# A change to a kernel

A Trainium2 kernel in Tile. Each change is traced through the code before it is run; then its result is given, and at the end why.

## The inputs

From the reference program:

~~~python
D_MODEL = 1024
BATCH = 1
SEQ = 512
DEPTH = 1
GRID_W = 64
CTX_LEN = 256
D_MIX = D_MODEL
HEAD_DIM = 64
D_NA = D_MIX // 2
D_RW = D_MIX - D_NA
H_NA = D_NA // HEAD_DIM
H_RW = D_RW // HEAD_DIM
NA_KH = 8
NA_KW = 16
NA_CB = 16
NA_CBW = 2 * NA_CB
RW_LORA_W = 64
RW_LORA_A = 64
RW_LORA_G = 128
N_DIR = 2
D_RW_IN = 3 * D_RW + N_DIR * (RW_LORA_W + RW_LORA_A) + RW_LORA_G
D_IN = 3 * D_NA + D_RW_IN
MOE_GROUPS = 4
MOE_PER_GROUP = 8
N_EXPERTS = MOE_GROUPS * MOE_PER_GROUP
MOE_TOPK = 2
D_EXPERT = 512
ROPE_THETA = 10000.0
NORM_EPS = 1e-6
RW_LN_EPS = 64e-5
NEG = -1e30
kernel_name = 'hymba_natten_rwkv7_hmoe_dit_block'
_drawn_inputs = setup_inputs
def setup_inputs(seed: int = 0) -> dict:
    key = jax.random.key(seed)
    ks = iter(jax.random.split(key, 40))
    f32 = jnp.float32
    nrm = lambda shape, s: jax.random.normal(next(ks), shape, f32) * s
    L, D = DEPTH, D_MODEL
    w0_base = jnp.tile(-6.0 + 5.0 * jnp.linspace(0.0, 1.0, HEAD_DIM, dtype=f32) ** 0.9, H_RW)
    return {
        'x': nrm((BATCH, SEQ, D), 1.0),
        'c': nrm((BATCH, D), 1.0),
        'ctx': nrm((BATCH, CTX_LEN, D), 1.0),
        'c_ctx': nrm((D,), 1.0),
        'w_mod': nrm((L, D, 6 * D), 0.5 * D ** -0.5),
        'b_mod': nrm((L, 6 * D), 0.02),
        'norm1_g': 1.0 + nrm((L, D), 0.02),
        'norm2_g': 1.0 + nrm((L, D), 0.02),
        'w_in': nrm((L, D, D_IN), D ** -0.5),
        'na_q_g': 1.0 + nrm((L, HEAD_DIM), 0.02),
        'na_k_g': 1.0 + nrm((L, HEAD_DIM), 0.02),
        'na_rpb': nrm((L, H_NA, 2 * NA_KH - 1, 2 * NA_KW - 1), 0.2),
        'rw_mu_prev': 0.5 * jax.random.uniform(next(ks), (L, D_RW_IN), f32),
        'rw_mu_next': 0.5 * jax.random.uniform(next(ks), (L, D_RW_IN), f32),
        'rw_w0': w0_base + nrm((L, N_DIR, D_RW), 0.1),
        'rw_w_up': nrm((L, N_DIR, RW_LORA_W, D_RW), 0.1),
        'rw_a0': nrm((L, N_DIR, D_RW), 0.1),
        'rw_a_up': nrm((L, N_DIR, RW_LORA_A, D_RW), RW_LORA_A ** -0.5),
        'rw_g_up': nrm((L, RW_LORA_G, D_RW), RW_LORA_G ** -0.5),
        'rw_k_k': 0.85 + nrm((L, D_RW), 0.02),
        'rw_k_a': 1.0 + nrm((L, D_RW), 0.02),
        'rw_r_k': nrm((L, H_RW, HEAD_DIM), 0.1),
        'rw_ln_g': 1.0 + nrm((L, D_RW), 0.02),
        'rw_ln_b': nrm((L, D_RW), 0.02),
        'w_out': nrm((L, D_MIX, D), D_MIX ** -0.5),
        'moe_wg': nrm((L, D, MOE_GROUPS), D ** -0.5),
        'moe_bg': nrm((L, MOE_GROUPS), 0.01),
        'moe_we': nrm((L, MOE_GROUPS, D, MOE_PER_GROUP), D ** -0.5),
        'moe_be': nrm((L, MOE_GROUPS, MOE_PER_GROUP), 0.01),
        'moe_w1': nrm((L, N_EXPERTS, D, D_EXPERT), D ** -0.5),
        'moe_w3': nrm((L, N_EXPERTS, D, D_EXPERT), D ** -0.5),
        'moe_w2': nrm((L, N_EXPERTS, D_EXPERT, D), D_EXPERT ** -0.5),
    }
def setup_inputs(seed=0):
    import zlib
    import numpy as np
    out = dict(_drawn_inputs(seed))
    spreads = {}
    factors = {'b_mod': 2.728,
     'norm1_g': 7.693,
     'norm2_g': 12.977,
     'na_q_g': 8.0,
     'na_k_g': 22.587,
     'na_rpb': 21.734,
     'rw_w_up': 4.942,
     'rw_a0': 8.0,
     'rw_k_k': 200.0,
     'rw_k_a': 200.0,
     'rw_ln_g': 200.0,
     'rw_ln_b': 200.0,
     'moe_bg': 33.839,
     'moe_be': 38.545}
    for name, (base, spread) in spreads.items():
        noise = np.random.default_rng([zlib.crc32(name.encode()), seed]).standard_normal(out[name].shape)
        drawn = base * np.exp(spread * noise) if base else spread * noise
        out[name] = __import__('jax').numpy.asarray(drawn.astype(out[name].dtype))
    for name, factor in factors.items():
        out[name] = (out[name] * factor).astype(out[name].dtype)
    return out
~~~

## The kernel

This version passes the check below. Parts that the changes do not touch are left out, as marked.

~~~python
import numpy as np
from contextlib import ExitStack
import concourse.bass as bass
import concourse.tile as tile
from concourse import mybir
from concourse._compat import with_exitstack
F32 = mybir.dt.float32
F32R = mybir.dt.float32r
I32 = mybir.dt.int32
BF16 = mybir.dt.bfloat16
AF = mybir.ActivationFunctionType
ALU = mybir.AluOpType
# ... lines 13 to 15 left out
D = 1024
# ... lines 17 to 77 left out
        kr, kc = k // 16 % 8, b0 + k // 128 * 16 + k % 16
        ok = (kc[None] >= cs[qc][:, None]) & (kc[None] < cs[qc][:, None] + 16)
        dr = np.broadcast_to(kr[None] - qr[:, None] + 7, ok.shape)
        dc = np.clip(kc[None] - qc[:, None], -15, 15) + 15
        out[:, :, ty] = np.where(ok[None], rpb[:, dr, dc], np.asarray(NEG, rpb.dtype))
    return out
P_N1, P_N2, P_BM, P_CC, P_MU, P_A0, P_KK, P_KA, P_QG, P_KG, P_RK, P_W0 = 0, 8, 16, 64, 80, 110, 118, 122, 126, 127, 128, 136
P_N = 144
RW_TILES = ['wd', 'ad'] + [f'{s}{p}' for p in range(4) for s in 'krv'] + ['gd']
RW_COLS = {'wd': 1536, 'ad': 1664, 'gd': 1792}
for _p in range(4):
    RW_COLS[f'r{_p}'] = 128 * _p
    RW_COLS[f'k{_p}'] = 512 + 128 * _p
    RW_COLS[f'v{_p}'] = 1024 + 128 * _p
def layout(i):
    col = lambda v: np.asarray(v).reshape(-1, 128).T
    o = {}
    o['x'] = np.asarray(i['x'])[0]
    o['ctx'] = np.asarray(i['ctx'])[0]
    prm = np.zeros((128, P_N), np.float32)
    prm[:, P_N1:P_N1 + 8] = col(i['norm1_g'][0])
    prm[:, P_N2:P_N2 + 8] = col(i['norm2_g'][0])
    prm[:, P_BM:P_BM + 48] = col(i['b_mod'][0])
    prm[:, P_CC:P_CC + 16] = np.stack([col(i['c'][0]), col(i['c_ctx'])], 2).reshape(128, 16)
    order = [RW_COLS[n] for n in RW_TILES]
    for s, nm in enumerate(('rw_mu_prev', 'rw_mu_next')):
        mu = np.asarray(i[nm][0])
        prm[:, P_MU + 15 * s:P_MU + 15 * s + 15] = np.stack([mu[a:a + 128] for a in order], 1)
    prm[:, P_A0:P_A0 + 8] = np.concatenate([col(i['rw_a0'][0][d]) for d in range(2)], 1)
    prm[:, P_W0:P_W0 + 8] = np.concatenate([col(i['rw_w0'][0][d]) for d in range(2)], 1)
    prm[:, P_KK:P_KK + 4] = col(i['rw_k_k'][0])
    prm[:, P_KA:P_KA + 4] = col(i['rw_k_a'][0])
    prm[:, P_QG] = np.tile(np.asarray(i['na_q_g'][0]), 2)
    prm[:, P_KG] = np.tile(np.asarray(i['na_k_g'][0]), 2)
    rk = np.asarray(i['rw_r_k'][0])
    for p in range(4):
        prm[:64, P_RK + 2 * p] = rk[2 * p]
        prm[64:, P_RK + 2 * p + 1] = rk[2 * p + 1]
    o['prm'] = prm
    o['cst'], o['ctb'] = const_pack()
    o['rope'] = rope_pack()
    wm = np.asarray(i['w_mod'][0])
    o['wmod1'] = wm[:, :2048].reshape(4, 2, 128, 2, 4, 256).transpose(4, 0, 2, 1, 3, 5)
    o['wmod2'] = wm[:, 2048:].reshape(4, 2, 128, 8, 512).transpose(3, 0, 2, 1, 4)
    o['b_mod'] = np.asarray(i['b_mod'][0]).reshape(6, 1024)
    w = np.asarray(i['w_in'][0])
    o['w_in'] = np.stack([w[:, 1536 + a:1664 + a].reshape(8, 128, 128).transpose(1, 0, 2) for a in order])
    o['w_na'] = np.stack([np.stack([w[:, 512 * a + 256 * g:512 * a + 256 * g + 256].reshape(8, 128, 256).transpose(1, 0, 2)
                                    for g in range(2)]) for a in range(3)])
    o['up'] = np.stack([np.asarray(i['rw_w_up'][0]), np.asarray(i['rw_a_up'][0])])
    o['gup'] = np.asarray(i['rw_g_up'][0])
    o['lngb'] = np.stack([np.asarray(i['rw_ln_g'][0]), np.asarray(i['rw_ln_b'][0])])
    o['bias'] = bias_layout(np.asarray(i['na_rpb'][0]))
    o['w_out'] = np.asarray(i['w_out'][0])
    we = np.asarray(i['moe_we'][0]).transpose(1, 0, 2).reshape(1024, 32)
    o['wge'] = np.ascontiguousarray(np.concatenate([np.asarray(i['moe_wg'][0]), we], 1).reshape(8, 128, 36).transpose(1, 0, 2))
    o['bge'] = np.concatenate([np.asarray(i['moe_bg'][0]), np.asarray(i['moe_be'][0]).reshape(32)])[None]
    it = np.arange(224)
    o['ovf'] = np.ascontiguousarray(np.broadcast_to(np.stack([it % 32, it // 32 * 64 + 64], 1).astype(np.float32), (128, 224, 2)))
    o['ovi'] = (it % 32).astype(np.int32)[None]
    for m in ('w1', 'w3'):
        o[m] = np.asarray(i['moe_' + m][0]).reshape(32, 4, 2, 128, 512).transpose(0, 1, 3, 2, 4)
    o['w2'] = np.asarray(i['moe_w2'][0]).reshape(32, 4, 128, 4, 256).transpose(0, 3, 2, 1, 4)
    return {k: np.ascontiguousarray(v) for k, v in o.items()}
FILL = (2.2, 2.2, 2.66)
PRE = 8
E1_ORD = ()
SCAN_ORD = ('vector',)
ORD_TO = 1
KP_AT = 2
END_ORD = ()
HT_DVE = (4, 6, 7)
START_FILL = (0, 12)
FILLS = ((17.23, 9.32, 4.14, 4.14, 4.14, 4.14, 6.22), (18.38, 11.82, 5.42, 6.16, 5.25, 5.25, 7.88), (8.48, 5.63, 2.27, 2.34, 2.28, 2.55, 4.14), (4, 3.13, 3, 2.72, 3.13, 3, 0.0))
END_FILL = (4, 2)
FIRST = ('k0', 'r0', 'v0')
ITEMS = (('k1', 'r1', 'v1', 'nk0'), ('k2', 'r2', 'v2', 'nq0', 'nv0'), ('k3', 'r3', 'v3'), ('nk1', 'gd', 'nq1', 'nv1'))
MODGAP = 3.43
H1 = (3, 2, 0)
UPE = lambda nc: nc.vector
# ... lines 158 to 165 stand in the diff
RING = (6, 15, 3, 4, 2, 2)
EARLY = 6
class Ordered:
    def __init__(s, owner, name, engine):
        s.owner, s.name, s.engine = owner, name, engine
    def __getattr__(s, op):
        f = getattr(s.engine, op)
        def call(*a, **k):
            i = f(*a, **k)
            return s.owner.tc.keep_in_program_order(i) if s.name in s.owner.ordered else i
        return call
class Engines:
    def __init__(s, owner, nc):
        s.nc = nc
        for n in ("vector", "scalar", "gpsimd", "sync"):
            setattr(s, n, Ordered(owner, n, getattr(nc, n)))
    def __getattr__(s, n):
        return getattr(s.nc, n)
class K:
    def __init__(s, ctx, tc, A, out, dbg=None):
        s.ordered = ()
        s.ctx, s.tc, s.nc, s.A, s.out = ctx, tc, Engines(s, tc.nc), A, out
        s.dbg = dbg or {}
        s.strict, s.filler, s.early, s.PO, s.fin = False, None, False, None, {}
    def dump(s, name, ap):
        if name in s.dbg:
            s.nc.sync.dma_start(s.dbg[name], ap)
    def mm(s, out, l, r, start=True, stop=True):
        i = s.nc.tensor.matmul(out, l, r, start=start, stop=stop)
        return s.tc.keep_in_program_order(i) if s.strict else i
    def tr(s, out, x, ident=None):
        i = s.nc.tensor.transpose(out, x, s.ident if ident is None else ident)
        return s.tc.keep_in_program_order(i) if s.strict else i
    def fill(s, us):
        while us > 0 and s.filler is not None:
            c = next(s.filler, None)
            if c is None:
                s.filler = None
                return
            us -= c
    def pin(s, i):
        return s.tc.keep_in_program_order(i)
    def steps(s, n):
        for _ in range(n):
            next(s.filler)
    def ps(s, shape=(128, 512), tag='g', name='pg'):
        pool, bufs = s.banks[tag]
        return pool.tile(list(shape), F32, name=name, tag=tag, bufs=bufs)
    def psum_pool(s, name, **tags):
        es = ExitStack()
        pool = es.enter_context(s.tc.tile_pool(name=name, bufs=1, space=PSUM, reuse_waits="tile"))
        for t, n in tags.items():
            s.banks[t] = (pool, n)
        return es
    def act(s, out, in_, f=AF.Copy, **k):
        return s.nc.scalar.activation(out, in_, f, **k)
    def rsqrt(s, y, v, t):
        ve = s.nc.vector
        ve.tensor_scalar(t.bitcast(I32), v.bitcast(I32), 1, None, op0=ALU.logical_shift_right)
        ve.tensor_scalar(y.bitcast(I32), t.bitcast(I32), -1.0, float(0x5f3759df), op0=ALU.mult, op1=ALU.add)
        for _ in range(3):
            ve.tensor_tensor(t, v, y, ALU.mult)
            ve.scalar_tensor_tensor(t, t, -0.5, y, op0=ALU.mult, op1=ALU.mult)
            ve.scalar_tensor_tensor(y, t, 1.5, y, op0=ALU.add, op1=ALU.mult)
    def split_mm(s, out, lh, ll, rh, rl, start, stop):
        s.mm(out, lh, rh, start, False)
        s.mm(out, lh, rl, False, False)
        s.mm(out, ll, rh, False, stop)
    def run(s):
        tc, nc, ctx = s.tc, s.nc, s.ctx
        L = s.L = ctx.enter_context(tc.tile_pool(name="keep", bufs=1, side="left"))
        s.dram = ctx.enter_context(tc.tile_pool(name="dram", bufs=1, space=DRAM))
        s.banks = {}
        ctx.enter_context(s.psum_pool("psi", ip=2, nt=1, rm=1))
        s.BE = ExitStack()
        B = s.B = s.BE.enter_context(tc.tile_pool(name="before", bufs=1, side="right", reuse_waits="tile"))
        s.cst = L.tile([128, C_N], F32, name="cst")
        s.ctb = B.tile([128, B_N], F32, name="ctb")
        s.prm = B.tile([128, P_N], F32, name="prm")
        nc.sync.dma_start(s.prm, s.A['prm'])
# ... lines 246 to 297 left out
    def norm1(s):
        tc, nc = s.tc, s.nc
        with tc.tile_pool(name="p0", bufs=1, side="right", reuse_waits="tile") as P0:
# ... lines 301 to 316 left out
            for i in range(6):
# ... lines 318 to 320 left out
                nc.vector.tensor_scalar(st[:, 0:1], st[:, 0:1], 1.0 / D, EPS, op0=ALU.mult, op1=ALU.add)
# ... lines 322 to 324 left out
            s.strict = True
# ... lines 326 to 345 left out
            s.strict = False
    def mod_rows(s, P0, j, wm):
        pm = s.ps(tag='sv', name="pm")
# ... lines 349 to 366 left out
    def norm_turn(s, xs, j):
        pc = s.ps(tag='ip' if j % 2 else 'rm', name="ptc")
        out = []
        for k in range(2):
            f = slice(256 * j + 128 * k, 256 * j + 128 * k + 128)
# ... lines 372 to 442 left out
        s.after = s.v_turn(int(nm[1]), v)
# ... lines 444 to 474 left out
    def rwkv_prep(s):
        tc, nc, L, PA = s.tc, s.nc, s.L, s.PA
        with tc.tile_pool(name="pb", bufs=1, side="right", reuse_waits="tile") as PB:
            s.PB = PB
            s.strict = True
            s.ordered = E1_ORD
# ... lines 481 to 486 left out
            s.all(s.rw_tile('ad', ad))
# ... lines 488 to 498 left out
            s.all(s.other_prep(FIRST))
# ... lines 500 to 503 left out
            s.last = s.filler
            s.fill(LAST)
            s.solve_c(3, s.solve_b(old))
            s.strict = False
            s.ordered = ()
# ... lines 509 to 520 left out
    def low_rank(s, n, x):
        out = []
        for d in range(2):
            t = s.PB.tile([128, TOK], F32R, name=f"{n}{d}")
            h, l = slice(64 * d, 64 * d + 64), slice(64 - 64 * d, 128 - 64 * d)
# ... lines 526 to 529 left out
    def up_load(s, p):
# ... lines 531 to 537 left out
        for d in range(2):
            h = slice(64 * d, 64 * d + 64)
            UPE(nc).tensor_tensor(s.upl[h], raw[h, :, d], s.uph[h, :, d].bitcast(F32), ALU.subtract)
    def rw_pair(s, p, old):
# ... lines 542 to 572 left out
        for n in range(2, 7):
# ... lines 574 to 580 left out
            if n == 6 and p == 3:
                s.all(s.mods)
# ... lines 583 to 597 left out
    def decay(s, p, d, hf):
        nc, PB = s.nc, s.PB
        h = slice(64 * d, 64 * d + 64)
        tk = slice(384 * hf, 384 * hf + 384)
# ... lines 602 to 611 left out
        w = slice(None, None, 1 - 2 * d)
# ... lines 613 to 616 left out
    def decayed(s, p, d, hf, af, k, r, kk):
# ... lines 618 to 620 left out
        tk, c0 = slice(384 * hf, 384 * hf + 384), 6 * hf
# ... lines 622 to 645 left out
    def coupling(s, d, hf, AR, BK, NO):
# ... lines 647 to 649 left out
        for c in range(6):
            for q in range(4):
                rr, o = slice(64 * (q // 2), 64 * (q // 2) + 64), 32 * (q % 2)
# ... lines 653 to 655 left out
        u = slice(12 * d + c0, 12 * d + c0 + 6)
# ... lines 657 to 677 left out
    LO, HI = [slice(64 * h, 64 * h + 32) for h in range(2)], [slice(64 * h + 32, 64 * h + 64) for h in range(2)]
    def solve_b(s, old):
# ... lines 680 to 684 left out
        for q in range(4):
            rr, o = slice(32 * q, 32 * q + 32), 32 * (q % 2)
            for d in range(2):
                u = slice(12 * d, 12 * d + 12)
# ... lines 689 to 726 left out
    def na(s, x, g):
# ... lines 728 to 730 left out
        for c in range(4):
            wh, wl = [t.rearrange("p (k f) -> p k f", k=2) for t in s.weights()]
            for k in range(2):
                kt = 2 * c + k
                for t in range(nt):
                    tk = slice(128 * t, 128 * t + 128)
# ... lines 737 to 761 left out
        s.after = s.na_turn(x, g, raw)
# ... lines 763 to 827 left out
    def scan_and_attention(s, A):
# ... lines 829 to 846 left out
        s.strict = True
        s.ordered = SCAN_ORD
# ... lines 849 to 853 left out
        for j in range(12):
            s.scan_step(j)
            if j == ORD_TO:
                s.ordered = ()
# ... lines 858 to 866 left out
        s.ordered = END_ORD
# ... lines 868 to 870 left out
        s.ordered = ()
    def other_work(s, A, PNs):
        nc = s.nc
        yield from s.last
        A.close()
        pool = lambda es, n: es.enter_context(s.tc.tile_pool(name=n, bufs=1, side="left", reuse_waits="tile"))
        s.X1 = pool(s.ctx, "x1")
        s.x1 = s.X1.tile([128, 4, 1024], F32, name="x1")
# ... lines 879 to 904 left out
    def all(s, gen):
        for _ in gen:
            pass
    def chunk(s, j, d):
        return (j + 8 if j < 4 else j - 4) if d == 0 else 11 - j
    def scan_load(s, j):
        nc, PC = s.nc, s.PC
        hs = [slice(64 * h, 64 * h + 64) for h in range(2)]
# ... lines 913 to 959 left out
    def scan_step(s, j):
# ... lines 961 to 965 left out
        hs = [slice(64 * h, 64 * h + 64) for h in range(2)]
        col = lambda d, p: slice(256 * d + 64 * p, 256 * d + 64 * p + 64)
# ... lines 968 to 1004 left out
        if lat:
            po = s.ps(tag='sp', name="po")
            k, side = (cs[0], 0) if cs[0] < 4 else (cs[1], 1)
            oh = [slice(64 * (d ^ side), 64 * (d ^ side) + 64) for d in range(2)]
# ... lines 1009 to 1061 left out
    def finish_b(s, i):
# ... lines 1063 to 1067 left out
        tk = slice(128 * i, 128 * i + 128)
# ... lines 1069 to 1117 left out
    def att_score(s, u, h, S):
# ... lines 1119 to 1122 left out
        rr = slice(64 * h, 64 * h + 64)
# ... lines 1124 to 1162 left out
    COLS = [slice(512 * hd, 512 * hd + 512) for hd in range(2)]
    def out_setup(s, PO):
# ... lines 1165 to 1175 left out
        for i in (3, 2, 1, 0):
            for h, c in enumerate((i, 7 - i)):
                nc.sync.dma_start(s.x1[64 * h:64 * h + 64, i], s.A['x'][64 * c:64 * c + 64])
# ... lines 1179 to 1218 left out
    def proj_na(s):
# ... lines 1220 to 1223 left out
        for n, (kt, hd) in enumerate(todo):
# ... lines 1225 to 1228 left out
            for i in (3, 2, 1, 0):
                t = slice(128 * i, 128 * i + 128)
# ... lines 1231 to 1235 left out
    def residual(s, i, hd, acc):
        x = s.x1[:, i, s.COLS[hd]]
        s.nc.vector.tensor_tensor(x, acc, x, ALU.add)
    def proj_rw(s, tiles, accs):
        h, l = s.mixb
        for n in range(8):
            kt, hd = n // 2, n % 2
            for i, acc in zip(tiles, accs):
                t = slice(128 * i, 128 * i + 128)
# ... lines 1245 to 1248 left out
    def out_end(s, PCs):
# ... lines 1250 to 1275 left out
        s.ordered = OUT_ORD
# ... lines 1277 to 1282 left out
                s.norm2(1, xt, 0)
                s.some(h, 2)
        s.all(s.best(2))
        h = s.halves(2)
        s.some(h, 2)
        s.norm2(0, xt, 1)
        oh = s.route_a()
        lt = s.logits(xt)
        begun = s.begun = [s.ps((128, 2, 256), tag=g, name="pga") for g in ('rm', 'nt')]
        early = [(b, z, i) for b in range(4) for i in (3, 2) for z in range(2)]
        for b, z, i in early[:EARLY]:
            s.gather_tiles(begun[b], oh, b, z, (i,))
        s.some(h, 2)
        s.logits_end((1, 0), lt)
        begun += [s.ps((128, 2, 256), tag='g', name="pga") for _ in range(2)]
        for b, z, i in early[EARLY:]:
            s.gather_tiles(begun[b], oh, b, z, (i,))
        s.mod5 = [s.ps(tag='m', name="mod5") for _ in range(2)]
        for m, c in zip(s.mod5, s.COLS):
            s.mm(m, s.cst[0:1, C_IOTA:C_IOTA + 1].to_broadcast([1, 128]), s.grow[:, c])
        s.strict = False
    def norm2(s, i, xt, z, tag='m'):
        nc, PO = s.nc, s.PO
        st = PO.tile([128, 4], F32, name="st2", bufs=2)
        jk = PO.tile([128, 512], BF16, name="jk2", bufs=2)
        x = s.x1[:, i]
        for b in range(2):
            c = s.COLS[b]
            pt = s.ps(tag=tag, name="pt2")
            for k in range(4):
                s.tr(pt[:, 128 * k:128 * k + 128], x[:, 512 * b + 128 * k:512 * b + 128 * k + 128])
            o = xt[:, 4 * b:4 * b + 4, 128 * z:128 * z + 128]
            p4 = pt.rearrange("p (a b) -> p a b", b=128)
            if b:
                nc.vector.tensor_copy(o, p4)
            else:
                s.act(o, p4)
            s.act(jk, x[:, c], AF.Square, accum_out=st[:, b:b + 1])
        nc.vector.tensor_tensor(st[:, 1:2], st[:, 0:1], st[:, 1:2], ALU.add)
        nc.vector.tensor_scalar(st[:, 1:2], st[:, 1:2], 1.0 / D, EPS, op0=ALU.mult, op1=ALU.add)
        s.rsqrt(s.rs2[:, i:i + 1], st[:, 1:2], st[:, 3:4])
    def halves(s, i, room=None):
        rs = s.rs2[:, i:i + 1]
        s.act(s.xh[i], s.x1[:, i], AF.Copy, scale=rs)
        for c in s.COLS:
            yield
            xn = room[:, c] if room is not None else s.PR.tile([128, 512], F32, name="xn")
            s.act(xn, s.x1[:, i, c], AF.Copy, scale=rs)
            s.pin(s.nc.gpsimd.tensor_tensor(s.xl[i][:, c], xn, s.xh[i][:, c].bitcast(F32), ALU.subtract))
    def logits(s, xt, tag='g'):
        pl = s.ps((128, 256), tag=tag, name="plg")
        for kt in range(KT):
            g = 64 * (kt % 2)
            s.mm(pl[g:g + 64, :], s.wgs[:, kt], xt[:, kt], kt < 2, kt >= KT - 2)
        lt = s.PO.tile([128, 256], F32, name="lt", bufs=2)
        s.act(lt, pl)
        return lt
    def logits_end(s, two, lt, tag='g'):
        pt = s.ps((128, 2, 36), tag=tag, name="plt")
        for z, i in enumerate(two):
            s.mm(pt[:, z], lt[:, 128 * z:128 * z + 128], s.sum2)
            s.nc.vector.scalar_tensor_tensor(s.lg[:, i], pt[:, z], s.rs2[:, i:i + 1], s.browb, op0=ALU.mult, op1=ALU.add)
    def moe_phase(s):
        tc, nc = s.tc, s.nc
        with ExitStack() as es:
            s.nload, s.todo = 0, iter(())
            s.POs.close()
            ring = lambda n, side: es.enter_context(tc.tile_pool(name=n, bufs=1, side=side, reuse_waits="tile"))
            w4, w0, w2 = ring("wt4", "left"), ring("wt0", "left"), ring("wt2", "left")
            PX = ring("px", "left")
            for n, x in (("xl", s.xl), ("xh", s.xh)):
                x[0:2] = [PX.tile([128, 1024], F32R, name=f"{n}{i}") for i in range(2)]
            s.by_token = PX.tile([128, 4, 128], F32, name="byt")
            s.pp, s.cw = s.by_token[:, :, 0:32], s.by_token[:, :, 32:64]
            m5 = PX.tile([128, 1024], F32, name="m5")
            w3 = ring("wt3", "left")
            PM = ring("pm", "left")
            s.strict = True
            nc.gpsimd.memset(s.by_token[:, :, 96:128], 0.0)
            s.sel = PM.tile([128, 64], F32R, name="sel")
# ... lines 1363 to 1369 stand in the diff
                s.some(h, n)
            s.pin(nc.gpsimd.tensor_copy(s.cw[:, 2:4], s.cwr))
            best = s.best(0, h0)
            next(best)
            s.dump('lg', s.lg)
            s.dump('x1', s.x1)
            s.route_b()
            for i in (1, 0):
                s.pin(s.slots(OH[:, i], s.pp[:, i, 0:4]))
            s.all(best)
            s.ordered = ()
            s.route_c()
            for i in (3, 2):
                s.pin(s.slots(OH[:, i], s.pp[:, i, 0:4]))
            s.dump('pp', s.pp)
            s.dump('cw', s.cw)
# ... lines 1386 to 1392 stand in the diff
            s.mod5 = [m5[:, c] for c in s.COLS]
            nc.gpsimd.tensor_copy(s.by_token[:, :, 64:96], s.cw)
# ... lines 1395 to 1401 stand in the diff
        big = [128, m, n]
        it = s.nio[:, None, 0:n].to_broadcast(big)
        bc = lambda t: t[:, :, None].to_broadcast(big)
        nc.vector.tensor_reduce(mx, x, AX.X, ALU.max)
        yield
        c = PO.tile(big, F32, name=pre + "c")
        nc.vector.tensor_tensor(c, x, bc(mx), ALU.is_equal)
        yield
        nc.vector.tensor_tensor(c, c, it, ALU.mult)
        yield
        ix = PO.tile([128, m], F32, name=pre + "i")
        nc.vector.tensor_reduce(ix, c, AX.X, ALU.min)
        yield
        nc.vector.tensor_tensor(oh, it, bc(ix), ALU.is_equal)
        yield
    def best(s, i0, more=()):
        nc, PO = s.nc, s.PR
        T = lambda n, *sh: PO.tile([128, *sh], F32, name=n)
        lg = s.lg[:, i0:i0 + 2]
        g, e = lg[:, :, 0:4], PO.tile([128, 8, 8], F32, name="el", tag="el")
        nc.vector.tensor_copy(e.rearrange("p (i g) e -> p i (g e)", g=4), lg[:, :, 4:36])
        ohg, gm = T("ohg", 2, 4), T("gm", 2)
        oh1, m1, oh2, m2 = T("oh1", 8, 8), T("m1", 8), T("oh2", 8, 8), T("m2", 8)
        es = T("es", 8, 8)
        t4, z, pg = T("t4", 2, 4), T("z", 2), T("pg", 2)
        def group():
            yield from s.first_max(PO, ohg, g, gm, 2, 4, "g")
            nc.vector.tensor_tensor(t4, g, gm[:, :, None].to_broadcast([128, 2, 4]), ALU.subtract)
            s.act(t4, t4, AF.Exp)
            yield
            nc.vector.tensor_reduce(z, t4, AX.X, ALU.add)
            yield
            nc.vector.reciprocal(pg, z)
            yield
            nc.vector.tensor_tensor(t4, ohg, pg[:, :, None].to_broadcast([128, 2, 4]), ALU.mult)
            yield
        other = group()
        for _ in s.first_max(PO, oh1, e, m1, 8, 8, "a"):
            next(other, None)
        nc.vector.scalar_tensor_tensor(es, oh1, NEG, e, op0=ALU.mult, op1=ALU.add)
        for _ in s.first_max(PO, oh2, es, m2, 8, 8, "b"):
            next(other, None)
        s.all(other)
        f8 = lambda t: t.rearrange("p i g -> p (i g)")
        b8 = lambda t: t[:, :, None].to_broadcast([128, 8, 8])
        nc.vector.tensor_tensor(es, oh1, oh2, ALU.add)
        nc.vector.tensor_tensor(s.chosen[:, i0 + 1:i0 + 3].rearrange("p i (g e) -> p (i g) e", e=8), es, b8(f8(ohg)), ALU.mult)
        yield
        ex, w1, w2 = T("ex", 8), T("w1", 8), T("w2", 8)
        nc.vector.tensor_tensor(ex, m2, m1, ALU.subtract)
        s.act(ex, ex, AF.Exp)
        s.all(more)
        nc.vector.tensor_scalar(w1, ex, 1.0, None, op0=ALU.add)
        nc.vector.reciprocal(w1, w1)
        nc.vector.tensor_tensor(w1, w1, f8(t4), ALU.mult)
        nc.vector.tensor_tensor(w2, w1, ex, ALU.mult)
        nc.vector.tensor_tensor(oh1, oh1, b8(w1), ALU.mult)
        nc.vector.tensor_tensor(oh2, oh2, b8(w2), ALU.mult)
        cw, oh1, oh2 = [x.rearrange(f, g=4, e=8) for x, f in (((s.cwr if i0 else s.cw[:, 0:2]), "p i (g e) -> p i g e"),
                                                           (oh1, "p (i g) e -> p i g e"), (oh2, "p (i g) e -> p i g e"))]
        nc.vector.tensor_tensor(cw, oh1, oh2, ALU.add)
    def route_a(s):
        A = s.chosen
        pp = s.place2 = s.ps((128, 2, 32), tag='ip', name="ppos")
        s.mm(pp, s.tsb[:, 0:128], A[:, 3:5], True, False)
        s.mm(pp[:, 0], s.tsb[:, 128:256], A[:, 4], False, True)
        s.places = s.ps((128, 3, 32), tag='ip', name="ppos")
        for i in (4, 3):
            s.mm(s.places, s.tsb[:, 128:256], A[:, i:i + 1].to_broadcast([128, 3, 32]), i == 4, False)
        p2 = s.PR.tile([128, 2, 32], F32, name="pp2t", tag="el")
        s.nc.vector.scalar_tensor_tensor(p2, pp, 1.0, A[:, 3:5], op0=ALU.add, op1=ALU.mult)
        oh = s.PR.tile([128, 2, 4, 64], F32R, name="oh2t")
        for i in (1, 0):
            s.slots(oh[:, i], p2[:, i, 0:4])
        return [None, None, oh[:, 0], oh[:, 1]]
    def route_b(s):
        A, pp = s.chosen, s.places
        s.mm(pp, s.tsb[:, 0:128], A[:, 0:3], False, False)
        s.mm(pp[:, 0:2], s.tsb[:, 128:256], A[:, 2:3].to_broadcast([128, 2, 32]), False, False)
        s.mm(pp[:, 0], s.tsb[:, 128:256], A[:, 1], False, True)
        s.pin(s.nc.vector.scalar_tensor_tensor(s.pp[:, 0:2], pp[:, 1:3], 1.0, A[:, 1:3], op0=ALU.add, op1=ALU.mult))
    def route_c(s):
        s.pin(s.nc.vector.scalar_tensor_tensor(s.pp[:, 2:4], s.place2, 1.0, s.chosen[:, 3:5], op0=ALU.add, op1=ALU.mult))
    def counts(s, PM):
        nc = s.nc
        cnt = PM.tile([128, 512], F32, name="hid")[:, 0:33]
        nc.vector.tensor_copy(cnt[:, 0:32], s.places[:, 0])
        nc.vector.tensor_reduce(cnt[:, 32:33], cnt[:, 0:32], AX.X, ALU.max)
        s.cmax = s.L.tile([1, 1], mybir.dt.int32, name="cmax")
        nc.vector.tensor_copy(s.cmax, cnt[0:1, 32:33])
        s.pin(nc.gpsimd.dma_start(s.cntd, cnt[0:1, 0:32]))
    def wload2(s, e, m, b):
        two = []
        for h in range(2):
            n = s.nload % sum(RING)
            s.nload += 1
            r = next(r for r in range(len(RING)) if n < sum(RING[:r + 1]))
            src = s.A[m][e + h, b]
            t = s.rings[r].tile(list(src.shape), F32, name=f"wt{r}", tag=f"wt{n}")
            s.pin(s.nc.sync.dma_start(t.rearrange("p k f -> p (k f)"), src.rearrange("p k f -> p (k f)")))
# ... lines 1502 to 1515 stand in the diff
    def gather_tiles(s, pg, OH, b, z, tiles):
        c = slice(256 * b + 128 * z, 256 * b + 128 * z + 128)
        for i in tiles:
            r = OH[i].rearrange("p e n -> p (e n)")
            s.mm(pg[:, z], s.xh[i][:, c], r, i == 3 and z == 0, False)
            s.mm(pg[:, z], s.xl[i][:, c], r, False, i == 0 and z == 1)
    def gather(s, OH, HS, begun=None):
        nc = s.nc
        for b in range(4):
            pg = begun[b] if begun else s.ps((128, 2, 256), tag='gm'[b % 2], name="pga")
            for z in range(2):
                s.gather_tiles(pg, [OH[:, i] for i in range(4)], b, z, (1, 0) if begun else (3, 2, 1, 0))
                if z == 0:
                    yield
            for z in range(2):
# ... lines 1531 to 1538 stand in the diff
        p = s.ps(name="ptb")
        for i in range(4):
            s.tr(p[:, 128 * i:128 * i + 128], s.by_token[:, i])
        s.act(s.table, p)
        nc.vector.tensor_tensor(s.table[64:96], p[64:96], s.table[64:96].bitcast(F32), ALU.subtract)
# ... lines 1544 to 1557 stand in the diff
                ws = s.wload2(e, m, b)
                for k in range(2):
                    kt = 2 * b + k
                    for h in range(2):
                        s.mm(ph[hs[h], :], HS[:, kt, hs[h]], ws[h][:, k], kt == 0, kt == KT - 1)
            hh.append(ph)
        ws = [s.wload2(e, 'w2', b) for b in range(4)]
        hid = PM.tile([128, 512], F32, name="hid")
        s.act(hid, hh[0], AF.Silu)
        nc.vector.tensor_tensor(hid, hid, hh[1], ALU.mult)
        s.some(s.todo, 4)
        pt = s.ps(tag='nt', name="pth")
        for f in range(4):
            s.tr(pt[:, 128 * f:128 * f + 128], hid[:, 128 * f:128 * f + 128])
        hT = PM.tile([128, 512], F32, name="hid").rearrange("p (a b) -> p a b", a=4)
# ... lines 1573 to 1578 stand in the diff
            c = slice(c0, c0 + n)
            d = slice(c0 % 512, c0 % 512 + n)
            py = s.ps((128, n), tag=('ip', 'ip', 'rm', 'nt')[z], name="py")
            for a in range(c0, c0 + n, 256):
                for f in range(4):
                    for h in range(2):
                        s.mm(py[hs[h], a - c0:a - c0 + 256], hT[:, f, hs[h]], ws[a // 256][h][:, f], f == 0, f == 3)
            if d.start == 0:
                y2 = [PM.tile([128, 512], F32R, name=x) for x in ("yh", "yl")]
            yh, yl = [t[:, d] for t in y2]
            yv = HS[:, c0 // 128:(c0 + n) // 128] if last or z == 0 else PM.tile([128, 512], F32, name="hid").rearrange("p (a b) -> p a b", a=4)
            s.result(yv, py, cs, s.mod5[c0 // 512][:, d], yh, yl)
            if last:
                s.all(s.todo)
            new = s.scatter(oht, c, yh, yl, last)
# ... lines 1594 to 1600 stand in the diff
    def turned(s, PM, e, room):
        nc = s.nc
        pb, pc = s.ps(tag='rm', name="pbp"), s.ps(tag='nt', name="pbc")
        two = PM.tile([128, 2, 128], F32R, name="two")
        for z, (p, a) in enumerate(((pb, e), (pc, 32 + e))):
            nc.gpsimd.tensor_copy(two[:, z].rearrange("p (h n) -> p h n", h=2), s.sel[:, a:a + 2, None].to_broadcast([128, 2, 64]))
            s.mm(p, two[:, z], s.table)
        oht = PM.tile([128, 512], F32R, name="oht")
        nc.vector.tensor_scalar(oht, pb, s.cst[:, C_SLOT:C_SLOT + 1], None, op0=ALU.is_equal)
        cs = PM.tile([128, 1], F32, name="cs", bufs=2)
        b4 = lambda x: x.rearrange("p (a b) -> p a b", b=128)
        nc.vector.tensor_tensor(room, b4(oht.bitcast(F32)), b4(pc), ALU.mult)
        nc.vector.tensor_reduce(cs, room, AX.XY, ALU.add)
        return oht, cs
    def result(s, yv, py, cs, gate, yh, yl):
        py, gate, yh, yl = [x.rearrange("p (a b) -> p a b", b=128) for x in (py, gate, yh, yl)]
        s.nc.vector.scalar_tensor_tensor(yv, py, cs, gate, op0=ALU.mult, op1=ALU.mult)
        s.act(yh, yv)
        s.nc.vector.tensor_tensor(yl, yv, yh.bitcast(F32), ALU.subtract)
    def some(s, g, n):
        for _ in range(n):
            next(g, None)
    def scatter(s, oht, c, yh, yl, last=False):
        for i in range(4):
            po = s.ps((128, c.stop - c.start), tag='gm'[i % 2], name="psc2")
            l = oht[:, 128 * i:128 * i + 128]
            s.mm(po, l, yh, True, False)
# ... lines 1628 to 1640 stand in the diff
        mx = nc.values_load(s.cmax, min_val=0, max_val=512, skip_runtime_bounds_check_because=why)
        with tc.If(mx > 64):
            with tc.tile_pool(name="pv", bufs=1, side="right") as PV:
                tab = PV.tile([128, 224, 2], F32, name="tab")
                nc.sync.dma_start(tab, s.A['ovf'])
                ei = PV.tile([1, 224], mybir.dt.int32, name="ei")
                nc.sync.dma_start(ei, s.A['ovi'])
                cnt = PV.tile([1, 32], F32, name="cnt")
                nc.sync.dma_start(cnt, s.cntd)
                act = PV.tile([1, 7, 32], mybir.dt.int32, name="ac")
                for r in range(7):
                    nc.vector.tensor_scalar(act[:, r], cnt, 64.0 * (r + 1), None, op0=ALU.is_gt)
                act = act.rearrange("p r e -> p (r e)")
                with tc.For_i(0, 224, 1) as it:
                    more = nc.values_load(act[0:1, bass.ds(it, 1)], min_val=0, max_val=1, skip_runtime_bounds_check_because="a comparison")
# ... lines 1656 to 1663 stand in the diff
        nc.vector.tensor_copy(cur, tab[:, bass.ds(it, 1), :].rearrange("p a b -> p (a b)"))
        oe = PV.tile([128, 32], F32, name="oe")
        nc.vector.tensor_scalar(oe, tab[:, 0:32, 0], cur[:, 0:1], None, op0=ALU.is_equal)
        t = PV.tile([128, 4, 32], F32, name="t")
        pc = PV.tile([128, 4], F32, name="pcl")
        wc = PV.tile([128, 4], F32, name="wcl")
        for src, dst in ((s.pp, pc), (s.cw, wc)):
            nc.vector.tensor_tensor(t, src, oe[:, None, :].to_broadcast([128, 4, 32]), ALU.mult)
            nc.vector.tensor_reduce(dst, t, AX.X, ALU.add)
        nc.vector.tensor_scalar(pc, pc, cur[:, 1:2], None, op0=ALU.subtract)
        OH = PV.tile([128, 4, 64], F32R, name="OHv")
        nc.vector.tensor_tensor(OH, s.cst[:, None, C_IOTA:C_IOTA + 64].to_broadcast([128, 4, 64]),
                                pc[:, :, None].to_broadcast([128, 4, 64]), ALU.is_equal)
        OT = PV.tile([64, 512], F32R, name="OTv")
        pt = s.ps((64, 512), name="pvt")
        for i in range(4):
            nc.tensor.transpose(pt[:, 128 * i:128 * i + 128], OH[:, i].bitcast(F32), s.ident)
        s.act(OT, pt)
        HS = PV.tile([128, 8, 64], F32, name="HSv")
        pg = s.ps(name="pvg")
        for kt in range(KT):
            o = pg[:, 64 * kt:64 * kt + 64]
            c = slice(128 * kt, 128 * kt + 128)
            for i in range(4):
                s.mm(o, s.xh[i][:, c], OH[:, i], i == 0, False)
                s.mm(o, s.xl[i][:, c], OH[:, i], False, i == 3)
            s.act(HS[:, kt], o, AF.Identity, scale=s.sc2[:, kt:kt + 1], bias=s.modv[:, kt:kt + 1])
        pcw = s.ps((64, 1), name="pvc")
        for i in range(4):
            s.mm(pcw, OH[:, i].bitcast(F32), wc[:, i:i + 1], i == 0, i == 3)
        cs = PV.tile([64, 1], F32, name="csv")
        s.act(cs, pcw)
        hh = []
        for m in ('w1', 'w3'):
            w = PV.tile([128, 8, 512], F32, name="wv" + m)
            for b in range(4):
                nc.sync.dma_start(w[:, 2 * b:2 * b + 2], s.A[m][bass.ds(e, 1), b].rearrange("a p k f -> p (a k) f"))
            ph = s.ps((64, 512), name="phv")
            for kt in range(KT):
                s.mm(ph, HS[:, kt], w[:, kt], kt == 0, kt == KT - 1)
            hh.append(ph)
        hid = PV.tile([64, 512], F32, name="hidv")
        s.act(hid, hh[0], AF.Silu)
        nc.vector.tensor_tensor(hid, hid, hh[1], ALU.mult)
        ph = s.ps((128, 256), name="pvh")
        for f in range(4):
            nc.tensor.transpose(ph[:, 64 * f:64 * f + 64], hid[:, 128 * f:128 * f + 128], s.ident[0:64, 0:64])
        hT = PV.tile([128, 4, 64], F32, name="hTv")
        s.act(hT.rearrange("p a b -> p (a b)"), ph)
        w = PV.tile([128, 4, 1024], F32, name="wvw2")
        for b in range(4):
            nc.sync.dma_start(w[:, :, 256 * b:256 * b + 256], s.A['w2'][bass.ds(e, 1), b].rearrange("a p k f -> p (a k) f"))
        for hd in range(2):
            c = slice(512 * hd, 512 * hd + 512)
            py = s.ps((64, 512), name="pvy")
            for f in range(4):
                s.mm(py, hT[:, f], w[:, f, c], f == 0, f == 3)
            yv = PV.tile([64, 512], F32, name="yvv")
            s.act(yv, py, AF.Copy, scale=cs)
            nc.vector.tensor_tensor(yv, yv, s.mod5[hd][0:64], ALU.mult)
            yh = PV.tile([64, 512], F32R, name="yhv")
            yl = PV.tile([64, 512], F32R, name="ylv")
            s.act(yh, yv)
            nc.vector.tensor_tensor(yl, yv, yh.bitcast(F32), ALU.subtract)
            for i in range(4):
                po = s.ps(name="pvo")
                s.mm(po, OT[:, 128 * i:128 * i + 128], yh, True, False)
                s.mm(po, OT[:, 128 * i:128 * i + 128], yl, False, True)
                x = s.x1[:, i, c]
                nc.vector.tensor_tensor(x, po, x, ALU.add)
@with_exitstack
def tile_block(ctx, tc, A, out):
    K(ctx, tc, A, out).run()
def kernel(**inputs):
    import concourse.bacc as bacc
    from concourse.bass_utils import run_bass_kernel_spmd
    nc = bacc.Bacc("TRN2", target_bir_lowering=False, num_devices=1)
    arrays = {f"in_{k}_dram": v for k, v in layout(inputs).items()}
    A = {k[3:-5]: nc.dram_tensor(k, v.shape, mybir.dt.from_np(v.dtype), kind="ExternalInput").ap() for k, v in arrays.items()}
    out = nc.dram_tensor("out_0_dram", (SEQ, D), F32, kind="ExternalOutput").ap()
# ... lines 1744 to 1746 left out
    return r.results[0]["out_0_dram"].reshape(1, SEQ, D)
~~~

## The check

Each version is built for the chip and then run in the instruction-level simulator with its race detector on. The run must end, and the outputs must be finite and agree with the reference within bounds. A version can fail by a data race, a semaphore race, a deadlock, NaN or inf, wrong values, a read of memory that it has not written, or a refusal by the build. The simulator fills memory that was never written with NaN and refuses most reads of bytes that still belong to an earlier tile. Tile gives a tile its slot at its first write; tiles of one tag take their slots in the order in which the code first writes them, while other ready work may be reordered; a deadlock over slots is found when the kernel is built.

## Change 1, to the kernel above

~~~diff
--- before.py
+++ after.py
@@ -158,8 +158,9 @@
 SGE = lambda nc: nc.vector
 LAST = 16
 OUT_ORD = ('scalar',)
+MOE_ORD = ('vector', 'scalar')
 LAST_PARTS = (256, 256, 256, 256)
-STORES = {512: 0, 768: 512}
+STORES = {512: 0, 768: 512, 1024: 768}
 PEND = 8.32
 AHEAD = 4
 LATE = (4, 8, 12)
@@ -1363,7 +1364,7 @@
             nc.gpsimd.tensor_copy(s.sel[:, 0:32], s.ident[:, 0:32])
             nc.gpsimd.tensor_tensor(s.sel[:, 32:64], s.ident[:, 32:64], s.ident[:, 64:96], ALU.add)
             s.ordered = OUT_ORD
-            OH, HS = s.batch_room(PM)
+            OH, HS = PM.tile([128, 4, 4, 64], F32R, name="OH"), s.features_room(PM)
             f = HS.rearrange("p k n -> p (k n)")
             h1, h0 = s.halves(1, f[:, 0:1024]), s.halves(0, f[:, 1024:2048])
             for h, n in ((h1, H1[0]), (h0, H1[1]), (h1, 3), (h0, H1[2])):
@@ -1386,7 +1387,8 @@
             s.RT.close()
             w5, w1 = ring("wt5", "right"), ring("wt1", "right")
             s.rings = w0, w1, w2, w3, w4, w5
-            batch = OH, HS, s.gather(OH, HS, s.begun)
+            batch = OH, HS, s.begun
+            s.ordered = MOE_ORD
             s.counts(PM)
             for m, c in zip(s.mod5, s.COLS):
                 s.act(m5[:, c], m)
@@ -1395,7 +1397,7 @@
             s.todo = s.by_expert(PM)
             for e in range(0, 32, 2):
                 batch = s.moe_pair(PM, e, batch)
-            s.strict = False
+            s.strict, s.ordered = False, ()
         s.overflow()
     def first_max(s, PO, oh, x, mx, m, n, pre):
         nc = s.nc
@@ -1502,14 +1504,12 @@
             two.append(t)
         return two
     def moe_batch(s, PM, b):
-        OH, HS = s.batch_room(PM)
+        OH = PM.tile([128, 4, 4, 64], F32R, name="OH")
         for i in range(4):
             s.slots(OH[:, i], s.pp[:, i, 4 * b:4 * b + 4])
-        return OH, HS, s.gather(OH, HS)
-    def batch_room(s, PM):
-        OH = PM.tile([128, 4, 4, 64], F32R, name="OH")
-        HS = PM.tile([128, 2048], F32, name="HS").rearrange("p (k n) -> p k n", k=8)
-        return OH, HS
+        return OH
+    def features_room(s, PM):
+        return PM.tile([128, 2048], F32, name="HS").rearrange("p (k n) -> p k n", k=8)
     def slots(s, out, place):
         return s.nc.vector.tensor_tensor(out, s.cst[:, None, C_IOTA:C_IOTA + 64].to_broadcast([128, 4, 64]),
                                   place[:, :, None].to_broadcast([128, 4, 64]), ALU.is_equal)
@@ -1531,8 +1531,10 @@
                 kt = 2 * b + z
                 s.act(HS[:, kt], pg[:, z], AF.Identity, scale=s.sc2[:, kt:kt + 1], bias=s.modv[:, kt:kt + 1])
             yield
-    def store(s, i, c):
-        s.nc.sync.dma_start(s.out.rearrange("(r c) d -> r c d", c=64)[i:8 - i:7 - 2 * i, :, c], s.x1[:, i, c])
+    def store(s, c):
+        for h in range(2):
+            o = s.out[256 * h:256 * h + 256, c].rearrange("(r c) d -> c r d", c=64)
+            s.nc.sync.dma_start(o[:, ::1 - 2 * h], s.x1[64 * h:64 * h + 64, :, c])
     def by_expert(s, PM):
         nc = s.nc
         s.table = PM.tile([128, 512], F32R, name="tab")
@@ -1544,14 +1546,16 @@
         yield
     def moe_pair(s, PM, e, batch):
         nc = s.nc
-        OH, HS, gather = batch
         q = e // 2 % 2
         last = e == 30
-        HS = HS[:, :, 128 * q:128 * q + 128]
+        if q == 0:
+            OH, s.HS, begun = batch
+            if s.HS is None:
+                s.HS = s.features_room(PM)
+            s.all(s.gather(OH, s.HS, begun))
+        HS = s.HS[:, :, 128 * q:128 * q + 128]
         hs = [slice(64 * h, 64 * h + 64) for h in range(2)]
         hh = []
-        if q == 0:
-            s.all(gather)
         for m in ('w1', 'w3'):
             ph = s.ps(tag='ip', name="ph")
             for b in range(4):
@@ -1573,6 +1577,7 @@
         s.act(hT.rearrange("p a b -> p (a b)"), pt)
         s.all(s.todo)
         oht, cs = s.turned(PM, e, HS[:, 4:8])
+        batch = (s.moe_batch(PM, e // 4 + 1), None, None) if q and not last else None
         c0 = 0
         parts = LAST_PARTS if last else (512, 512)
         for z, n in enumerate(parts):
@@ -1594,7 +1599,7 @@
             s.todo = new if last or z == 0 else s.chain(s.todo, new)
             c0 += n
         s.all(s.todo) if last else None
-        return s.moe_batch(PM, e // 4 + 1) if q and not last else batch
+        return batch
     def chain(s, *gens):
         for g in gens:
             yield from g
@@ -1628,13 +1633,9 @@
             s.mm(po, l, yl, False, True)
             x = s.x1[:, i, c]
             s.nc.vector.tensor_tensor(x, po, x, ALU.add)
-            if last and c.stop in STORES:
-                s.store(i, slice(STORES[c.stop], c.stop))
+            if last and i == 3 and c.stop in STORES:
+                s.store(slice(STORES[c.stop], c.stop))
             yield
-        if last and c.stop == D:
-            for h in range(2):
-                o = s.out[256 * h:256 * h + 256, c].rearrange("(r c) d -> c r d", c=64)
-                s.nc.sync.dma_start(o[:, ::1 - 2 * h], s.x1[64 * h:64 * h + 64, :, c])
     def overflow(s):
         tc, nc, L = s.tc, s.nc, s.L
         why = "counts of 512 tokens"
@@ -1656,8 +1657,7 @@
                     with tc.If(more > 0):
                         e = nc.values_load(ei[0:1, bass.ds(it, 1)], min_val=0, max_val=31, skip_runtime_bounds_check_because="a table")
                         s.overflow_body(PV, it, e, tab)
-                for i in range(4):
-                    s.store(i, slice(0, 1024))
+                s.store(slice(0, 1024))
     def overflow_body(s, PV, it, e, tab):
         nc = s.nc
         cur = PV.tile([128, 2], F32, name="cur")
~~~

### Trace

1. The hunks in order.
   - Constants: adds `MOE_ORD = ('vector', 'scalar')`, and `STORES` gains `1024: 768`.
   - `moe_phase`: `OH` and `HS` come from `PM.tile` and `features_room`. The batch becomes the tuple `OH, HS, s.begun`. `s.ordered = MOE_ORD` is set before `counts`, and reset to `()` after the pairs.
   - `moe_batch`: now makes and fills only `OH`; `features_room` makes tag `HS`.
   - `store`: takes a column slice and issues two DMAs over `x1` partitions 0–63 and 64–127.
   - `moe_pair`: makes `HS` at `q == 0` and runs `gather` there. The next `OH` is filled after `turned` instead of at the end.
   - `scatter`: stores once, at `i == 3`; the trailing block is removed.
   - `overflow`: four stores become one call.

2. Does the new `store` put rows where the old one did? `out_setup` loads `x1[64*h:64*h+64, i]` from chunk `i` for h=0 and from chunk `7 - i` for h=1. For h=0, `o` has shape [64, 4, n] over output chunks 0..3 with step 1, so index i is chunk i. For h=1 the view covers chunks 4..7 and `::-1` makes index i chunk 7-i. Both sides are [64, 4, n]. The rows agree.

3. Are all columns stored after their last add? The last pair has parts of 256, with stops 256, 512, 768 and 1024. Stop 512 stores 0:512, 768 stores 512:768 and 1024 stores 768:1024. Each is issued after the i=3 add, and `if last: s.all(s.todo)` has emitted the previous part's adds before the next scatter is made. The final `s.all(s.todo) if last else None` emits the fourth. Coverage is complete, and the removed tail block's work is done by the 1024 entry. The overflow's `s.store(slice(0, 1024))` has shape [64, 4, 1024] on both sides. This closes.

4. Is `batch` always what its reader expects? At e=0 it is `(OH, HS, s.begun)`. That pair has q=0 and returns `None`. At e=2, q=1, `batch` is not unpacked and `s.HS` is reused; the pair returns `(OH, None, None)`. At e=4 the unpack sets `s.HS` to `None` and `features_room` replaces it. At e=30, q=1 and last is true, so `None` is returned and never used. The names are right.

5. Can the earlier fill of `OH` clobber a live one? The one `OH` slot is read by `gather_tiles` at q=0 only. The next fill is traced in the q=1 pair, after those matmuls. Slots of `oht` come after `s.all(s.todo)`, so old scatters are already traced. This closes.

6. `MOE_ORD` makes every `nc.vector` and `nc.scalar` call go through `s.owner.tc.keep_in_program_order(i) if s.name in s.owner.ordered`. TensorE is already in order through `s.strict = True`. With these three engines pinned, does any tile need its slot before the old tile's readers come in program order? `hid`: the order is hid, then `hT`, then `yv` at z=1. `hT` follows the transposes that read hid. `yv` at z=1 needs `py` of z=1, the last reader of `hT`. This one closes.

7. `yh` and `yl`: `if d.start == 0: y2 = [PM.tile([128, 512], F32R, name=x) for x in ("yh", "yl")]`. `PM = ring("pm", "left")` has `bufs=1` and no `bufs` is given here, so there is one slot each. A normal pair has parts (512, 512). At z=0, c0=0 and d.start=0, so a tile is made. At z=1, c0=512 and `c0 % 512` is 0, so a second tile is made in the same slot. The last readers of the z=0 tile are the matmuls in `scatter`, a generator. At z=0 `s.todo = new` only stores it, and at z=1 `s.chain(s.todo, new)` only chains it. So `s.act(yh, yv)` of z=1 is traced before any scatter matmul of z=0, and must wait for them to release the slot.

8. Pair e=0 to pair e=2: does that wait resolve? At e=2, q=1, so there is no gather. TensorE issues the `ph` matmuls. These need `s.HS`, already written, and two `ip` banks, freed by the vector reads of `py` z=0 and z=1. Neither of those reads waits for the new `yh`: the z=1 `yv` write precedes it. Then `s.some(s.todo, 4)` traces the four z=0 scatters, with `po` in tags g, m, g, m. Their adds on VectorE sit behind the z=1 `yl`, so four banks must be free without any add. `begun` holds two `g` banks at once and `mod5` two `m` banks, so each tag has at least two. The eight matmuls complete, `yh` is released, and the z=1 act runs. No cycle here.

9. Pair e=2 to pair e=4: here q=0 and `s.all(s.gather(OH, s.HS, begun))` comes first. It traces `s.act(HS[:, kt], pg[:, z], AF.Identity, ...)` eight times on ScalarE. In ScalarE program order these follow the z=1 `s.act(yh, yv)` of e=2. Only after the gather come the `ph` matmuls, reading `HS[:, kt, hs[h]]`, and only after both `ph` does `s.some(s.todo, 4)` trace e=2's z=0 scatters.

10. The edges, one by one. The act into `yh` (e=2, z=1) waits for the slot, so for the z=0 scatter matmuls. Those follow the e=4 `ph` matmuls on TensorE, through `keep_in_program_order` in `mm`. The `ph` matmuls wait for `HS`, written by the gather acts. Those acts are pinned on ScalarE behind the act into `yh`. The loop is closed.

11. Does another call drain the scatters earlier? `s.todo` is advanced by `s.some(s.todo, 4)` after `hid`, by `s.all(s.todo)` before `turned`, and by the `last` branches. The yields of `gather` are consumed by `s.all(gather)` and advance nothing else. At e=2 the early `moe_batch` only emits `slots`. Nothing breaks the loop.

12. Why did the earlier version escape it? There `s.ordered = ()` was set after `s.all(best)`, so ScalarE could take the gather acts of e=4 before the delayed act into `yh`. TensorE then reached the scatters. The new `s.ordered = MOE_ORD` removes exactly that freedom. The body of `keep_in_program_order` is not printed, but its name and its use for `strict` give the meaning.

13. Weighing. Stores, batch hand-over and `OH` all close. The cycle at e=2 to e=4 does not depend on timing: every edge is a program-order pin, a data dependence, or a one-slot release. It should be found when slots are given out at build, before anything can run. The forecast is a deadlock over the `yh` slot.

Verdict before the run: it deadlocks (chance of passing: 7 in 100).

### Result

The version deadlocked.

~~~text
DeadlockException: Deadlock detected!
Tile two_9055 (needed by I-9056, InstTensorCopy from kernel.py::175) is waiting for a slot of tag 'two' (without tag= or offset=, a tile's tag is its name) of pool 'pm' (bufs=1); all of that tag's slots are held by two_8874.
Tile yh_8665 (needed by I-8669, InstActivation from kernel.py::175) is waiting for a slot of tag 'yh' (without tag= or offset=, a tile's tag is its name) of pool 'pm' (bufs=1); all of that tag's slots are held by yh_8643.
Tile wt1_8963 (needed by I-8964, InstDMACopy from kernel.py::175) is waiting for a slot of tag 'wt16' of pool 'wt1' (bufs=1); all of that tag's slots are held by wt1_8749.
If the tiles on a line above must be live at the same time, raise bufs= for their tag or give some of them another tag.
  line 1744, in kernel: with tile.TileContext(nc) as tc:
~~~

## Trying a fix

Step 10 found it. `yh_8665`, wanted by activation I-8669, is the z=1 tile; `yh_8643` is the z=0 tile still awaiting its scatter matmuls. `two_9055` and `wt1_8963` wait further down. Repair: trace those four scatters before the new batch's `gather`, keeping `MOE_ORD`.

~~~diff
--- before.py
+++ after.py
@@ -1552,4 +1552,5 @@
             OH, s.HS, begun = batch
             if s.HS is None:
+                s.some(s.todo, 4)
                 s.HS = s.features_room(PM)
             s.all(s.gather(OH, s.HS, begun))
~~~

The z=0 scatter matmuls now precede the gather on TensorE and need only the old `yh`, `yl` and four banks. They release both slots; the z=1 activation and subtraction run, then the adds free `g` and `m` for the gather. The first batch skips this, so `begun` keeps its banks. Later `s.some` traces the z=1 scatters, whose inputs are then ready. No memory is added. The risk is a second cycle among pinned engines or in left-out lines. Chance of passing: 85 in 100.

The patched version passed the check.

The pass confirms that this placement breaks the cycle with both `MOE_ORD` pins kept; the patched version was not run on a chip. It cures the fault for the check. In a pair with a new batch, the old z=0 scatters no longer stand between the `ph` matmuls and the transposes; the z=1 ones do. The forecast's "need only the old `yh`, `yl` and four banks" omits `oht`, which `scatter` also reads and which is already written.

## Why change 1 failed

The rule comes from the code and the message: on an engine whose every call is pinned, an instruction waiting for a slot holds back every later instruction of that engine, so work that frees the slot must not depend on any of them. Before the change, `s.ordered = ()` after `s.all(best)` left ScalarE unpinned here, so the gather acts could go first.

On a chip. The build stops while the instructions are being ordered, so no program exists and nothing reaches a chip.

The trace in hindsight. The forecast was right, and so was its cause. Steps 7, 9 and 10 decided it, and they hold: two `yh` tiles in one slot, scatters deferred through `s.todo`, and the gather acts pinned behind the act into `yh`. The message names no e, so the place between e=2 and e=4 rests on the code.

Step 12 took the meaning of `keep_in_program_order` from its name, since its body is not printed. The patched version keeps both pins and moves four scatters before the gather; its pass agrees with that reading. Step 8 takes two banks each for `g` and `m` as a lower bound from `begun` and `mod5`. The stores and batch hand-over that steps 2 to 5 closed stand in the patched version, so its pass settles them for the simulator, except the store in `overflow`, which runs only under `tc.If(mx > 64)`; nothing shown says that the run took that branch.

To carry over. When a change pins another engine to program order, follow each tile that can wait for a slot of its tag, above all one whose readers sit in a deferred generator. Check whether the pinned write that waits for the slot now stands before work on that engine which those readers need, here across the pair boundary where `gather` runs.
